# A change to a kernel

A Trainium2 kernel in raw Bass. Each change is traced through the code before it is run; then its result is given, and at the end why.

## The inputs

From the reference program:

~~~python
D_MODEL = 1024
BATCH = 1
SEQ = 512
DEPTH = 2
HEAD_DIM = 64
H_A = D_MODEL // HEAD_DIM
KV_A = 4
G_A = H_A // KV_A
WINDOW_A = 128
BLOCK_A = 128
H_B = D_MODEL // HEAD_DIM
DILATED_GROUPS = ((128, 1), (512, 4), (2048, 16))
N_GROUPS_B = len(DILATED_GROUPS)
BLOCK_B = 64
D_FF = -(-8 * D_MODEL // (3 * 256)) * 256
RMS_EPS = 1e-6
NEG = -1e30
DEPTH_2 = 1
CTX_LEN = 256
GRID_W = 64
H_M = 8
D_HM = 64
W_M = H_M * D_HM
H_R = 8
D_HR = 64
W_R = H_R * D_HR
MIX_W = W_M + W_R
W_LORA = 64
A_LORA = 64
G_LORA = 128
CONV_K = 3
CONV_CH = 2 * W_M + 3 * W_R
SECTION_WIDTHS = (W_M, W_M, W_R, W_R, W_R, W_M, W_M, 4 * H_M, W_LORA, W_LORA, A_LORA, G_LORA)
IN_COLS = sum(SECTION_WIDTHS)
SPLIT_POINTS = tuple(int(v) for v in np.cumsum(SECTION_WIDTHS)[:-1])
CHUNK = 64
N_GROUPS = 4
E_PER_GROUP = 8
N_EXPERTS = N_GROUPS * E_PER_GROUP
TOP_K_IN_GROUP = 2
D_EXPERT = 512
MOE_BLOCK = 256
ALPHA = (2.0 * DEPTH_2) ** 0.25
BETA = (8.0 * DEPTH_2) ** -0.25
DECAY_SCALE = math.exp(-0.5)
def setup_inputs(seed=0):
    out = dict(first_inputs(seed))
    for name, value in second_inputs(seed + 1).items():
        if name != "x":
            out[name + "_2"] = value
    return out
def setup_inputs(seed=0):
    import zlib
    import numpy as np
    out = dict(_drawn_inputs(seed))
    spreads = {}
    factors = {'norm_mix': 3.337,
     'sink_a': 21.344,
     'ctx_2': 3.955,
     'c_ctx_2': 3.542,
     'm_bias_i_2': 14.157,
     'm_bias_f_2': 2.698,
     'm_norm_w_2': 4.641,
     'r_kk_2': 138.409,
     'r_ka_2': 3.158,
     'r_norm_w_2': 4.119,
     'r_norm_b_2': 19.394,
     'ln2_b_2': 2.823,
     'rt_g_b_2': 19.681,
     'rt_e_b_2': 14.563}
    for name, (base, spread) in spreads.items():
        noise = np.random.default_rng([zlib.crc32(name.encode()), seed]).standard_normal(out[name].shape)
        drawn = base * np.exp(spread * noise) if base else spread * noise
        out[name] = jnp.asarray(drawn.astype(out[name].dtype))
    for name, factor in factors.items():
        out[name] = (out[name] * factor).astype(out[name].dtype)
    return out
~~~

## The kernel

This version passes the check below. Parts that the changes do not touch are left out, as marked.

~~~python
from contextlib import ExitStack
import numpy as np
import concourse.bass as bass
from concourse import mybir
F32 = mybir.dt.float32
F32R = mybir.dt.float32r
U32 = mybir.dt.uint32
ALU = mybir.AluOpType
ACT = mybir.ActivationFunctionType
AX = mybir.AxisListType
P = 128
D = 1024
DC = D // P
T = 512
TT = T // P
DH = 64
# ... lines 17 to 35 left out
        self.at, self.split, self.whole_units = 0, 0, 0
# ... lines 37 to 85 left out
def over(eng, count, step, body, least=2):
# ... lines 87 to 94 left out
    pe.matmul(dst, a[0], b[0], start=start, stop=False)
    pe.matmul(dst, a[0], b[1], start=False, stop=False)
    return pe.matmul(dst, a[1], b[0], start=False, stop=stop)
# ... lines 98 to 108 left out
    def __init__(self, ctx, nc, c, x, h, gain, name, columns=0, fresh=False):
        self.c, self.x, self.h, self.gain, self.columns, self.fresh = c, x, h, gain, columns, fresh
# ... lines 111 to 186 left out
        def sb(n, shape, dt=F32):
            return ctx.enter_context(nc.sbuf_tensor(f"{name}_{n}", shape, dt))
# ... lines 189 to 195 left out
        sq = Squares(c, x, squares_of, (squares, added_up))
        gate_done, silu_ready, whole_ready, hidden_hi_ready, hidden_ready, down_done, added = normed.use(rest)
        bank = c.bank
# ... lines 199 to 313 left out
        self.c, self.src, self.parts, self.rows, self.scale, self.shift, self.kept = c, src, parts, rows, scale, shift, kept
# ... lines 315 to 358 left out
    def place(self, act):
        for k in range(DC):
            act.wait_ge(self.scaled, k + 1)
            act.activation(self.src[:, k, :], self.src[:, k, :], ACT.Identity, bias=self.shift(k), scale=self.scale(k)).then_inc(self.placed, 1)
            if k >= 1:
                self.high(act, k - 1)
        self.high(act, DC - 1)
# ... lines 366 to 373 left out
        sq = Squares(c, x, ctx.enter_context(nc.sbuf_tensor(f"{name}_squares", [P, 2, T], F32)), (squared, added_up))
        bank = c.bank
# ... lines 376 to 455 left out
    bank = c.bank
# ... lines 457 to 548 left out
        def sb(n, shape):
            return ctx.enter_context(nc.sbuf_tensor(f"ada_{n}", shape, F32))
# ... lines 551 to 553 left out
        self.spread, self.pick, self.rows = sb("spread", [P, DC, ADA_WIDE]), sb("pick", [P, ADA_WIDE]), sb("rows", [P, self.n_out * P])
# ... lines 555 to 574 left out
        rows = self.rows[:, :].rearrange("p (m q i) -> p q m i", q=ADA_TILES, i=ADA_WIDE)
# ... lines 576 to 594 left out
def attention_stage(nc, c, w, items, name, sink, project=None, modulation=None):
# ... lines 596 to 601 left out
    with ExitStack() as ctx:
        def sb(n, shape):
            return ctx.enter_context(nc.sbuf_tensor(f"{name}_{n}", shape, F32))
# ... lines 605 to 616 left out
        per = project.chunks if project else 0
# ... lines 618 to 634 left out
        def chunks_after(i):
            if not project or i >= N:
                return []
            pair, j = i // in_pair + 1, i % in_pair
# ... lines 639 to 643 left out
        with nc.Block() as block:
# ... lines 645 to 662 left out
            def _(pe):
                def pair_chunk(pair, j, ks=range(DC)):
                    n = pair * per + j
                    if ks[0] == 0:
                        before = n - 1 if n < per else n
# ... lines 668 to 677 left out
                def transposes(i, half):
                    n = 2 * i + half
                    pe.wait_ge(prob_scaled, n + 1)
                    before = n - 2 if DEEP == 2 or i >= N - in_pair + 1 or len(PT(i, half)) == 2 else n - 1
# ... lines 682 to 823 left out
def attention_a_items(q, k_, v, dist, o):
    items = []
    for m in range(DC):
        heads = [m // 4 * 8 + m % 4 + 4 * half for half in range(2)]
        kvs = [m // 4 * 2 + half for half in range(2)]
        rows = [slice(half * DH, (half + 1) * DH) for half in range(2)]
        for b in range(TT):
            first, last = max(0, b - 1), min(TT, b + 2)
# ... lines 832 to 842 left out
        rows = [slice(half * DH, (half + 1) * DH) for half in range(2)]
# ... lines 844 to 855 left out
class ProjectB:
# ... lines 857 to 861 left out
    def copy(self, eng, w, pair, j, done, copied):
        n = pair * self.chunks + j
        if n % 2 == 0:
            eng.wait_ge(done, n // 2 + 1)
        else:
            eng.wait_ge(w.used, w.at + n // 2 + 1)
        src, dst, rstd = self.bank_of(pair, j), self.qk[pair % 2][:, j, :], self.c.rstd[:, :]
        if j != 1:
            src, rstd = (v.rearrange("p (i r) -> p r i", r=4) for v in (src, rstd))
            dst = dst.rearrange("p (r i) -> p r i", r=4)
        if j % 2 == 0:
            eng.scalar_tensor_tensor(out=dst, in0=src, scalar=self.scale[:, pair:pair + 1], in1=rstd, op0=ALU.mult, op1=ALU.mult).then_inc(copied, 1)
        else:
            eng.tensor_tensor(dst, src, rstd, ALU.mult).then_inc(copied, 1)
# ... lines 876 to 948 left out
NH = 8
# ... lines 950 to 974 left out
        self.z, self.sq = room[:, 0:DC, :], room[:, DC:DC + 2, :]
# ... lines 976 to 982 left out
        for to, of in self.loads:
# ... lines 984 to 1048 left out
    def step(ins, wait=True):
# ... lines 1050 to 1056 left out
class Gates:
# ... lines 1058 to 1063 left out
        g.bm, g.rows = self.b, (self.low, self.reset, self.m)
    def use(self, semaphores):
        (self.dve_step, self.neg_ready, self.exp_ready, self.ln_ready, self.pre_ready, self.post_ready, self.turned, self.cleared) = semaphores
    def vector(self, dve):
# ... lines 1068 to 1072 left out
        step = chain_of(dve, self.dve_step)
# ... lines 1074 to 1083 left out
        for side, rev in ((slice(0, 32), False), (slice(32, GR), True)):
# ... lines 1085 to 1096 left out
        for d in range(2):
            side = slice(SIDE[d], SIDE[d] + 8)
# ... lines 1099 to 1123 left out
def project_in_stage(nc, c, w, h, u, pads, entry, gates, constants):
# ... lines 1125 to 1146 left out
    with nc.Block() as block:
# ... lines 1148 to 1163 left out
        def _(pe):
            entry.tensor(pe)
            for n, (kind, m) in enumerate(items):
# ... lines 1167 to 1171 left out
                first = P // 2 if kind == "lf" else 0
                wide = P // 2 if kind in ("la", "li", "lf") else P
# ... lines 1174 to 1195 left out
        def _(act):
# ... lines 1197 to 1204 left out
            for n, (kind, m) in enumerate(items):
# ... lines 1206 to 1224 left out
                elif kind in ("li", "lf"):
                    dst, b = (u.li, u.bias[0:64, 0:1]) if kind == "li" else (u.lf, u.bias[0:64, 1:2])
# ... lines 1227 to 1237 left out
        def _(dve):
            entry.vector(dve)
            for m in range(CONV_CHUNKS):
# ... lines 1241 to 1245 left out
                def weight(dy, dx):
                    col = COLS["conv"] + (3 * dy + dx) * CONV_CHUNKS + m
# ... lines 1248 to 1303 left out
def mlstm_stage(nc, c, u, g, hsum):
    with ExitStack() as ctx:
        def sb(n, shape):
            return ctx.enter_context(nc.sbuf_tensor(f"ml_{n}", shape, F32))
# ... lines 1308 to 1322 left out
        with nc.Block() as block:
# ... lines 1324 to 1393 left out
            def _(dve):
# ... lines 1395 to 1420 left out
                for n, (d, p, t) in enumerate(steps):
# ... lines 1422 to 1437 left out
                    if t >= 2:
                        for q in range(2):
# ... lines 1440 to 1454 left out
                            hs = hsum[:, t - 2, :].rearrange("p (m a e) -> p a m e", a=2, e=DH)[:, q, :, :]
# ... lines 1456 to 1465 left out
LEVELS = 7
def rwkv_prepare_stage(nc, c, u, r, f, rates_of, mask_loads):
    N = 2 * MC
    RB = 2
    with ExitStack() as ctx:
        def sb(n, shape):
            return ctx.enter_context(nc.sbuf_tensor(f"rp_{n}", shape, F32))
# ... lines 1473 to 1482 left out
        sq = early[:, 0:2 * TA].rearrange("p (i t) -> p i t", t=TA)
# ... lines 1484 to 1494 left out
        col = lambda name, m: c.cols[:, COLS[name] + m:COLS[name] + m + 1]
# ... lines 1496 to 1505 left out
        with nc.Block() as block:
            @block.sync
            def _(sp):
# ... lines 1509 to 1511 left out
                for i, (m, d) in enumerate(order):
                    sp.wait_ge(m_done, i + 1)
                    first = ORDER[d][0]
# ... lines 1515 to 1682 left out
            def _(dve):
# ... lines 1684 to 1716 left out
                dve.tensor_copy(heads.rearrange("p m (a q) -> p (m a) q", a=2), c.ident[:, 0:P:16].unsqueeze(2).broadcast_to([P, 2 * MC, DH])).then_inc(heads_ready, 1)
                dve.wait_ge(square_summed, MC)
                dve.tensor_scalar(rn[:, :], c.wide[3][:, 0:TA], 1e-24, None, ALU.max).then_inc(safe_ready, 1)
# ... lines 1720 to 1751 left out
def rwkv_stage(nc, c, r, f, masks, hsum, mixed, mo, room):
    with ExitStack() as ctx:
        def sb(n, shape, dt=F32):
            return ctx.enter_context(nc.sbuf_tensor(f"rw_{n}", shape, dt))
        both = range(2)
        G = [nc.alloc_sbuf_tensor_at("rw_G0", [P, 2, NH, 4 * P], F32, offset=room.ring_at), sb("G1", [P, 2, NH, 4 * P])]
        F = [nc.alloc_sbuf_tensor_at("rw_F0", [P, 2, MC, 4, P], F32, offset=room.x_at), sb("F1", [P, 2, MC, 4, P])]
        X, XT = [sb(f"X{d}", [P, 2, NH, DH]) for d in both], [sb(f"XT{d}", [P, 2, NH, DH]) for d in both]
        full = [sb(f"full{d}", [P, NH, P]) for d in both]
        Q = [sb(f"Q{d}", [P, NH, DH]) for d in both]
        tm = [sb(f"tm{d}", [P, 2, DM]) for d in both]
# ... lines 1763 to 1769 stand in the diff
        fresh = c.semaphores("rw", [f"{n}{d}" for n in names for d in both] + ["norm_step", "var_ready", "root_ready", "normed", "turned", "mixed",
                                                                               "x_taken"])
        loaded = fresh[0:2], fresh[2:4]
        (au_done, filled, x_started, pair_done, pair_masked, xt_started, q_done, q_ready, xx_done, x_ready, diagonal_ready, cleared,
         tm_done, tm_copied, base_done, base_ready, u_done, u_ready, y_done, y_added, gain_done, s2_ready,
         s_ready, baseT_done, baseT_ready) = [fresh[n:n + 2] for n in range(4, 2 * len(names), 2)]
        norm_step, var_ready, root_ready, normed, turned, mixed_ready, x_taken = fresh[2 * len(names):]
        QB, XB, XTB = c.bank[0], c.bank[1], c.bank[2:4]
        side = [c.bank[4:6], c.bank[6:8]]
        half = [slice(0, DH), slice(DH, P)]
        LAST = LEVELS - 1
        def tile(p, d):
# ... lines 1782 to 1787 stand in the diff
            return slice(4 * g, 4 * g + 4)
        def earlier_x(p, k, d, g):
            return SLOTS * ((LAST - 1) * p + k - 1) + 2 * g + d
        def source(d):
            return d
        def by_four(bank, at):
            return bank[:, at:at + 4 * DH].rearrange("p (h t) -> p h t", h=4)
        with nc.Block() as block:
            @block.sync
            def _(sp):
                for p in range(TAT):
                    for d in both:
# ... lines 1800 to 1806 left out
                        sp.dma_start(F[d][:, p % 2, :, :, :], f.scratch[d, tile(p, d)]).then_inc(loaded[p % 2][d], 16)
            @block.gpsimd
            def _(pool):
                def fill(p, d):
                    if p >= 2:
                        pool.wait_ge(xx_done[d], step_no(p - 2, LAST, 1) + 1)
                        pool.wait_ge(diagonal_ready[d], 4 * (p - 1))
                    for y in (X, XT):
                        pool.tensor_copy(y[d][:, p % 2, :, :], masks.ident[:, :].unsqueeze(1).broadcast_to([P, NH, DH])).then_inc(filled[d], 1)
                def diagonal(p, d, g):
                    pool.wait_ge(x_ready[d], step_no(p, LAST - 1, g) + 1)
                    if p >= 1:
                        pool.wait_ge(u_done[d], p)
                    for b in both:
                        pool.tensor_copy(full[d][half[b], group(g), half[b]], XT[d][half[b], p % 2, group(g), :]).then_inc(diagonal_ready[d], 1)
# ... lines 1822 to 1837 left out
            def _(pe):
                def starts(p, d):
                    pe.wait_ge(loaded[p % 2][d], 16 * (p // 2 + 1))
                    if p >= 2:
                        pe.wait_ge(s_ready[d], p)
                    elif p == 1:
                        pe.wait_ge(mixed_ready, MC)
# ... lines 1845 to 1851 stand in the diff
                    if m == 0:
                        pe.wait_ge(x_started[d], 2 * (p + 1))
                    else:
                        pe.wait_ge(pair_masked[d], p * NH + 2 * m)
# ... lines 1856 to 1870 stand in the diff
                        pe.wait_ge(pair_masked[d], p * NH + 4 * g + 4)
                    else:
# ... lines 1873 to 1889 stand in the diff
                        pe.wait_ge(xt_started[d], 4 * p + 2 * g + 2)
                    if n >= 1:
# ... lines 1892 to 1909 stand in the diff
                        for m in range(MC):
                            mm = pe.transpose(side[d][a][:, m * P:(m + 1) * P], F[d][:, p % 2, m, 2 + a, :], c.ident[:, :])
                        mm.then_inc(tm_done[d], 1)
                def chain(p, d, part):
                    t = tile(p, d)
                    pairs_of_heads = [(m, [(a, half[a], slice((2 * m + a) * DH, (2 * m + a + 1) * DH)) for a in both]) for m in range(MC)]
                    if part == 0:
                        if p < TAT - 1:
                            pe.wait_ge(tm_copied[d], 2 * (p + 1))
                        else:
                            pe.wait_ge(pair_masked[d], TAT * NH)
                        pe.wait_ge(s_ready[d], p + 1)
                        for m, heads in pairs_of_heads:
                            ts = slice(m * P, (m + 1) * P)
                            def state(first):
                                for a, rows, hs in heads:
                                    mm = pe.matmul(side[d][0][rows, ts], S[d][rows, m, :], F[d][rows, p % 2, m, 0, :], start=first, stop=not first)
# ... lines 1927 to 1933 stand in the diff
                                values(False)
                            else:
                                values(True)
                                mm = state(False)
# ... lines 1938 to 1943 left out
                    elif part == 2:
                        pe.wait_ge(base_ready[d], p + 1)
                        pe.wait_ge(x_ready[d], step_no(p, LAST, 1) + 1)
# ... lines 1947 to 1954 left out
                    else:
                        pe.wait_ge(u_ready[d], 2 * p + 2)
                        if t >= 2:
                            for m, heads in pairs_of_heads:
                                ts = slice(m * P, (m + 1) * P)
                                def state(first):
                                    for a, rows, hs in heads:
                                        mm = pe.matmul(side[d][0][rows, ts], S[d][rows, m, :], F[d][rows, p % 2, m, 1, :], start=first, stop=not first)
# ... lines 1963 to 1971 stand in the diff
                                    state(True)
                                    mm = corrected(False)
                                else:
                                    corrected(True)
# ... lines 1976 to 1985 left out
                def turn_hidden():
                    pe.wait_ge(normed, TT)
                    for m in range(MC):
                        for t in range(TT):
                            mm = pe.transpose(side[m // 2][m % 2][:, t * P:(t + 1) * P], hsum[:, t, m * P:(m + 1) * P], c.ident[:, :])
# ... lines 1991 to 1993 left out
                for m in range(MC):
                    for d in both:
                        pairs(0, d, m)
                for p in range(TAT):
# ... lines 1998 to 2010 stand in the diff
                                    turn(p - 1, at)
                                elif at in (2, 3):
                                    chain(p - 1, at - 2, 0)
                                elif at in (4, 5):
# ... lines 2015 to 2031 left out
            def _(dve):
                for d in both:
                    dve.memset(S[d][:, :, :], 0.0).then_inc(s_ready[d], 1)
                    dve.memset(full[d][half[1 - source(d)], :, half[source(d)]], 0.0).then_inc(cleared[d], 1)
                def start_x(p, d):
                    dve.wait_ge(au_done[d], p + 1)
                    dve.wait_ge(filled[d], 2 * p + 2)
                    for a in both:
                        dve.copy_predicated(X[d][:, p % 2, a:NH:2, :], masks.level[:, d, 0, :].unsqueeze(1).broadcast_to([P, MC, DH]),
                                            by_four(side[d][a], 0)).then_inc(x_started[d], 1)
# ... lines 2042 to 2060 stand in the diff
                        a = source(d)
                        if p >= 1:
                            dve.wait_ge(u_done[d], p)
                        dve.tensor_copy(full[d][half[a], group(g), half[1 - a]], by_four(XTB[d], 0)[half[a]]).then_inc(x_ready[d], 1)
                def finish(p, d):
# ... lines 2066 to 2076 left out
                    if p < TAT - 1:
                        dve.tensor_tensor(S2[d][:, :, :], S[d][:, :, :], by_four(side[d][1], 0), ALU.add).then_inc(s2_ready[d], 1)
# ... lines 2079 to 2084 left out
                def center_hidden(t):
# ... lines 2086 to 2091 left out
                    dve.tensor_scalar(st[:, t, 1, :], st[:, t, 1, :], 1.0 / DH, LN_EPS, ALU.mult, ALU.add).then_inc(var_ready, 1)
                def scale_hidden(t):
# ... lines 2094 to 2096 left out
                    dve.tensor_tensor(x, x, st[:, t, 3, :].unsqueeze(2).broadcast_to([P, NH, DH]), ALU.mult).then_inc(normed, 1)
# ... lines 2098 to 2132 left out
                grow(TAT - 1, LAST, 1, 1)
# ... lines 2134 to 2136 left out
            def _(act):
                def carry_q(p, k, d, g):
                    n = step_no(p, k, g)
                    act.wait_ge(q_done[d], n + 1)
# ... lines 2141 to 2147 stand in the diff
                        act.copy(tm[d][:, a, :], side[d][a]).then_inc(tm_copied[d], 1)
                def carry(p, d, part):
                    if part == 0:
                        act.wait_ge(baseT_done[d], p + 1)
                        act.copy(baseT[d], side[d][0].rearrange("p (m t) -> p m t", t=P)).then_inc(baseT_ready[d], 1)
                    elif part == 1:
                        act.wait_ge(base_done[d], p + 1)
                        act.copy(base[d][:, :, :], side[d][1].rearrange("p (h e) -> p h e", e=DH)).then_inc(base_ready[d], 1)
                    else:
                        act.wait_ge(u_done[d], p + 1)
                        for a in both:
                            act.copy(U[d][:, group(a), :], by_four(side[d][a], 0)).then_inc(u_ready[d], 1)
                for p in range(TAT):
                    for k in range(1, LEVELS):
                        for s in range(SLOTS):
# ... lines 2163 to 2173 left out
                            elif at in (3, 5, 7, 9):
                                t = at // 2 - 1
                                act.wait_ge(var_ready, t + 1)
                                act.activation(st[:, t, 2, :], st[:, t, 1, :], ACT.Sqrt).then_inc(root_ready, 1)
# ... lines 2178 to 2180 left out
class HeadNorm:
    NAMES = ("hn_heads_ready", "hn_summed", "hn_centered", "hn_squared", "hn_square_summed", "hn_var_ready", "hn_root_ready", "hn_rstd_ready",
             "hn_gain_ready", "hn_spread", "hn_shift_ready", "hn_scaled", "hn_gained", "hn_mixed_ready", "x_back")
    def __init__(self, ctx, nc, c, mixed, g, bonus):
        self.c, self.g, self.bonus = c, g, bonus
        self.y = [mixed[:, MC + m, :] for m in range(MC)]
        self.sq, self.gain = (ctx.enter_context(nc.sbuf_tensor(f"hn_{n}", [P, MC, T], F32)) for n in ("sq", "gain"))
        self.rstd = ctx.enter_context(nc.sbuf_tensor("hn_rstd", [P, T], F32))
# ... lines 2189 to 2194 left out
    def col(self, name, m):
        return self.c.cols[:, COLS[name] + m:COLS[name] + m + 1]
# ... lines 2197 to 2255 left out
        self.step = chain_of(dve, self.norm_step)
# ... lines 2257 to 2270 left out
def route_stage(nc, c, w, o, x, kept, g, bonus, rows, hT, consts, loads, route, tokens):
    NR = E_GROUPS + EXPERTS
    rt, rt_bias, iota, earlier, pairs = consts
    with ExitStack() as ctx:
        def sb(n, shape, dt=F32):
            return ctx.enter_context(nc.sbuf_tensor(f"rt_{n}", shape, dt))
# ... lines 2277 to 2279 left out
        eg, sums, group = sb("eg", [P, TT, E_GROUPS]), sb("sums", [P, TT, 8]), sb("group", [P, TT])
# ... lines 2281 to 2296 left out
        before, total = counts[:, 0:TT * EXPERTS], counts[:, TT * EXPERTS:]
# ... lines 2298 to 2520 left out
def experts_stage(nc, c, w, route, tokens, pair_rows, rows_of, rows_loaded):
    ALL = U_EXPERT * EXPERTS
    base = w.at
    with ExitStack() as ctx:
        def sb(n, shape, dt=F32):
            return ctx.enter_context(nc.sbuf_tensor(f"ex_{n}", shape, dt))
        w_hi, w_lo = [sb(f"w_hi{i}", [P, UNIT], F32R) for i in range(RING)], [sb(f"w_lo{i}", [P, UNIT], F32R) for i in range(RING)]
        rows, results = route.tokens, sb("results", [P, 2, D])
# ... lines 2529 to 2538 left out
        GATE, UP, DOWN, XT, HT = c.bank[0], c.bank[1], c.bank[2:4], c.wide[2], c.bank[6]
# ... lines 2540 to 2735 left out
        def sb(n, shape):
            return ctx.enter_context(nc.sbuf_tensor(f"tail_{n}", shape, F32))
        both, x = sb("both", [P, TT, 2, D]), route.normed
# ... lines 2739 to 2783 left out
class Bag:
    pass
def second_block(nc, c, w, a, x, mod, mod1, mod_rows, ctx_parts, out, upto, dump):
    with ExitStack() as block_ctx:
        def sb(n, shape, dt=F32):
            return block_ctx.enter_context(nc.sbuf_tensor(n, shape, dt))
        c.same = sb("same", [P, P])
# ... lines 2791 to 2797 left out
        def at(part, which=0, plus=False):
            return lambda k: (mod1 if plus else mod)[:, part * DC + k, which:which + 1]
        with ExitStack() as mixer_ctx:
            def sm(n, shape, dt=F32):
                return mixer_ctx.enter_context(nc.sbuf_tensor(n, shape, dt))
# ... lines 2803 to 2816 left out
            with ExitStack() as in_ctx:
                def si(n, shape, dt=F32):
                    return in_ctx.enter_context(nc.sbuf_tensor(n, shape, dt))
# ... lines 2820 to 2822 left out
                with ExitStack() as m_ctx:
                    def smm(n, shape, dt=F32):
                        return m_ctx.enter_context(nc.sbuf_tensor(n, shape, dt))
# ... lines 2826 to 2830 left out
                    with ExitStack() as p_ctx:
                        def sp_(n, shape, dt=F32):
                            return p_ctx.enter_context(nc.sbuf_tensor(n, shape, dt))
# ... lines 2834 to 2854 left out
                    g.sc = nc.alloc_sbuf_tensor_at("ml_sc", [P, 4, 4, P], F32, offset=c.ring_at)
                    g.hout = raw[:, 2 * DM:3 * DM].rearrange("p (i e t) -> p i e t", i=2, t=DH)
                    g.qi, g.decay = view(4096, 2 * MC, T).rearrange("p (d m) t -> p d m t", d=2), smm("decay", [P, 2, MC, TAT])
                    g.ktm = view(8192, TAT, DM)
                    g.kw, g.expo = view(2048, 2, DM), view(3072, 8, P).rearrange("p (i e) t -> p i e t", i=2)
                    gates_stage(nc, c, u, g, [(r.lowrank[:, :, :], a["lowrank"])])
# ... lines 2861 to 2870 stand in the diff
                rwkv_prepare_stage(nc, c, u, r, f, a["rates"], masks.loads)
            with ExitStack() as r_ctx:
                rwkv_stage(nc, c, r, f, masks, hsum, mixed, u.mo, c)
            if upto == 8:
# ... lines 2875 to 2877 left out
            hT, rows = late[:, 8192:8192 + 2 * D].rearrange("p (i k t) -> p i k t", i=2, t=P), Bag()
# ... lines 2879 to 2884 left out
        rows, rows_loaded = Bag(), nc.alloc_semaphore("tail_rows_loaded")
        rows.gate, rows.scale, rows.shift = [sb(f"tail_row_{n}", [P, D])[:, :] for n in ("g2", "ln2_g", "ln2_b")]
# ... lines 2887 to 2892 left out
COLS = {}
def columns(names):
    at = 0
    for n, wide in names:
# ... lines 2897 to 2903 left out
def first_block(nc, c, w, a, x, mod, mod1, mod_rows, ctx_parts, upto, dump):
    with ExitStack() as first:
        h = tuple(first.enter_context(nc.sbuf_tensor(n, [P, DC, T], F32R)) for n in ("h_hi", "h_lo"))
        w.hi = [first.enter_context(nc.sbuf_tensor(f"unit_hi{i}", [P, UNIT], F32R)) for i in range(2)]
        c.rstd, c.squares = (first.enter_context(nc.sbuf_tensor(n, [P, T], F32)) for n in ("rstd", "squares"))
        c.rstd_columns = first.enter_context(nc.sbuf_tensor("rstd_columns", [P, 2, TT], F32))
        with ExitStack() as layer:
            def sl(n, shape):
                return layer.enter_context(nc.sbuf_tensor(n, shape, F32))
            q, k_, v, o = sl("q_a", [P, DC, T]), sl("k_a", [P, 2, T]), sl("v_a", [P, TT, 2 * P]), sl("o_a", [P, DC, T])
            dist, sink, scale = sl("dist_a", [P, 3 * P]), sl("sink", [P, HEADS]), sl("q_scale_a", [P, DC])
            cond, ada_b, ctx_in = sl("cond", [P, DC, 2]), sl("ada_b", [P, 6 * DC]), sl("ctx_in", [P, DC, CTX])
            project_a_stage(nc, c, w, h, x, a["x"], a["ident"], COLS["norm_mix0"], q, k_, v, (scale[:, :], a["q_scale_a"]),
                            [(dist[:, :], a["dist_a"]), (sink[:, :], a["sink"].partition_broadcast(P)), (cond[:, :, :], a["cond"]),
                             (ada_b[:, :], a["ada_b"]), (ctx_in[:, :, :], a["ctx"])])
            with ExitStack() as m_ctx:
                modulation = Modulation(m_ctx, nc, c, w, cond[:, :, :], ada_b[:, :], mod, mod1)
                attention_stage(nc, c, w, attention_a_items(q, k_, v, dist, o), "att_a", sink, modulation=modulation)
            parts = [layer.enter_context(nc.sbuf_tensor(f"ctx_{n}", [P, DC, CTX], F32R)) for n in ("hi", "lo")]
            context = ContextNorm(c, ctx_in, parts, layer.enter_context(nc.sbuf_tensor("ctx_rows", [P, 3, CTX], F32)),
                                  lambda k: mod1[:, DC + k, 1:2], lambda k: mod[:, k, 1:2], ctx_parts)
            out_stage(nc, c, w, o, h, x, "out_a", context=context)
        if upto == 1:
            return dump(x)
        rows = [(mod_rows[n].rearrange("(k p) -> p k", p=P), source[:, part * DC:(part + 1) * DC, 0])
                for n, source, part in ((GATE1, mod, 2), (SHIFT2, mod, 3), (SCALE2, mod1, 4), (GATE2, mod, 5))]
        ffn_stage(nc, c, w, h, x, COLS["norm_ffn0"], "ffn0", rows=rows)
        if upto == 2:
            return dump(x)
        with ExitStack() as layer:
            def sl(n, shape, dt=F32):
                return layer.enter_context(nc.sbuf_tensor(n, shape, dt))
            v = sl("v_b", [P, 3, TT, D])
            kept, o = nc.dram_tensor("x_kept", [P, DC, T], F32, kind="Internal").ap(), x
            qk = [sl(f"qk{i}", [P, 6, T]) for i in range(2)]
            dist, scale = sl("dist_b", [P, TT, T + 2 * P], mybir.dt.bfloat16), sl("q_scale_b", [P, DC])
            values_b_stage(nc, c, w, h, x, COLS["norm_mix1"], v,
                           (dist[:, :, :], a["dist_b"]), [(scale[:, :], a["q_scale_b"]), (kept, x[:, :, :])])
            attention_stage(nc, c, w, attention_b_items(qk, v, dist, o), "att_b", None, ProjectB(c, h, qk, scale))
            out_stage(nc, c, w, o, h, x, "out_b", kept=kept)
        if upto == 3:
            return dump(x)
        ffn_stage(nc, c, w, h, x, COLS["norm_ffn1"], "ffn1", COLS["norm_final"], ahead=0)
        if upto == 4:
            return dump(x)
        return True
def program(nc, a, out, upto=99, dump=None):
    with ExitStack() as ctx:
        def sb(n, shape, dt=F32):
            return ctx.enter_context(nc.sbuf_tensor(n, shape, dt))
# ... lines 2954 to 2960 left out
        c.wide = [ctx.enter_context(nc.psum_tensor(f"wide{i}", [P, 1024], F32)) for i in range(4)]
        c.bank = [c.wide[i // 2][:, i % 2 * 512:(i % 2 + 1) * 512] for i in range(8)]
# ... lines 2963 to 2982 left out
        mod_rows = nc.dram_tensor("mod_rows", [4, D], F32, kind="Internal").ap()
        ctx_parts = [nc.dram_tensor(n, [P, DC, CTX], F32, kind="Internal").ap() for n in ("normed_ctx_hi", "normed_ctx_lo")]
# ... lines 2985 to 3013 left out
        for half in range(2):
# ... lines 3015 to 3023 left out
    at = np.cumsum([0, DM, DM, DM, DM, DM, DM, DM, 4 * NH, 64, 64, 64, P])
# ... lines 3025 to 3049 left out
def query_scales():
    heads_a = [[m // 4 * 8 + m % 4 + 4 * half for half in range(2)] for m in range(DC)]
    heads_b = [[2 * m + half for half in range(2)] for m in range(DC)]
    return [np.repeat(np.array([[DH ** -0.5 / -slopes()[h] for h in hs] for hs in heads], np.float32).T, DH, 0) for heads in (heads_a, heads_b)]
def mixer_constants():
    pair = np.zeros((P, 8, P), np.float32)
    for d in range(2):
        for h in range(NH):
            pair[SIDE[d] + h, d * MC + h // 2, h % 2 * DH:h % 2 * DH + DH] = 1
    i = np.arange(P)
    same = (i[:, None] // DH == i[None, :] // DH).astype(np.float32)
# ... lines 3061 to 3067 stand in the diff
    since = [np.concatenate([u_.astype(np.float32) - u_[:, mid:mid + 1], u_[:, mid:mid + 1], whole], 1) for u_, mid in zip(upto, (DH - 1, DH))]
    level = np.zeros((P, 2, LEVELS - 1, P), np.uint32)
    for k in range(LEVELS - 1):
        in_block = i[:, None] >> (k + 1) == i[None, :] >> (k + 1)
        high, low = i[:, None] >> k & 1, i[None, :] >> k & 1
        level[:, 0, k, :] = in_block & (high == 1) & (low == 0)
        level[:, 1, k, :] = in_block & (high == 0) & (low == 1)
# ... lines 3075 to 3085 left out
    of = lambda name: i[name + "_2"][0].reshape(-1)
# ... lines 3087 to 3129 left out
~~~

## The check

Each version is built for the chip and then run in the instruction-level simulator with its race detector on. The run must end, and the outputs must be finite and agree with the reference within bounds. A version can fail by a data race, a semaphore race, a deadlock, NaN or inf, wrong values, a read of memory that it has not written, or a refusal by the build. The simulator fills memory that was never written with NaN and refuses most reads of bytes that still belong to an earlier tile.

## Change 1, to the kernel above

~~~diff
--- before.py
+++ after.py
@@ -1763,7 +1763,8 @@
         base, U = [sb(f"base{d}", [P, NH, DH]) for d in both], [sb(f"U{d}", [P, NH, DH]) for d in both]
         baseT = [base[d][:, :, :].rearrange("p h e -> p (h e)").rearrange("p (m t) -> p m t", t=P) for d in both]
         S, S2 = [sb(f"S{d}", [P, MC, DH]) for d in both], [sb(f"S2{d}", [P, MC, DH]) for d in both]
-        sq, st = base[0][:, :, :].rearrange("p h e -> p (h e)"), sb("st", [P, TT, 4, NH])
+        sq = base[0][:, :, :].rearrange("p h e -> p (h e)")
+        st = U[0][:, 0:2, :].rearrange("p i (t h) -> p (i t h)", h=NH).rearrange("p (t n h) -> p t n h", t=TT, n=4)
         names = ("loaded0", "loaded1", "au_done", "filled", "x_started", "pair_done", "pair_masked", "xt_started", "q_done", "q_ready",
                  "xx_done", "x_ready", "diagonal_ready", "cleared", "tm_done", "tm_copied", "base_done", "base_ready", "u_done",
                  "u_ready", "y_done", "y_added", "gain_done", "s2_ready", "s_ready", "baseT_done", "baseT_ready")
@@ -1782,6 +1783,20 @@
             return ORDER[d][p]
         def place(h):
             return h % 2 * 4 + h // 2
+        def crossed(h):
+            return h % 4 != 3
+        def home(h, b):
+            return half[1 - b] if crossed(h) else half[b]
+        def col(h, i, wide=1):
+            at = (i if crossed(h) else (i - 1) % 4) * P
+            return slice(at, at + wide * P)
+        def straight_x(d):
+            return XTB[d][:, 4 * DH:5 * DH]
+        def straight_q(d):
+            return XTB[d][:, 5 * DH:6 * DH]
+        def first_block(h, b):
+            at = col(h, 0).start + b * DH
+            return slice(at, at + DH)
         def step_no(p, k, g):
             return 2 * (LAST * p + k - 1) + g
         def group(g):
@@ -1845,7 +1860,7 @@
                     for h in range(NH):
                         rows, m = half[h % 2], h // 2
                         for b in both:
-                            mm = pe.matmul(side[d][h % 2][half[1 - b], m * DH:(m + 1) * DH], F[d][rows, p % 2, m, 0, half[b]],
+                            mm = pe.matmul(side[d][h % 2][home(h, b), m * DH:(m + 1) * DH], F[d][rows, p % 2, m, 0, half[b]],
                                            F[d][rows, p % 2, m, 2, half[b]], start=True, stop=True)
                     mm.then_inc(au_done[d], 1)
                 def pairs(p, d, m):
@@ -1856,15 +1871,15 @@
                     for h in (2 * m, 2 * m + 1):
                         rows = half[h % 2]
                         for b in both:
-                            pe.matmul(side[d][h % 2][half[1 - b], 0:P], F[d][rows, p % 2, m, 2, half[b]], F[d][rows, p % 2, m, 0, :], start=True, stop=True)
+                            pe.matmul(side[d][h % 2][home(h, b), col(h, 0)], F[d][rows, p % 2, m, 2, half[b]], F[d][rows, p % 2, m, 0, :], start=True, stop=True)
                     for h in (2 * m, 2 * m + 1):
                         rows = half[h % 2]
-                        pe.matmul(side[d][h % 2][:, P:2 * P], F[d][rows, p % 2, m, 2, :], F[d][rows, p % 2, m, 1, :], start=True, stop=True)
+                        pe.matmul(side[d][h % 2][:, col(h, 1)], F[d][rows, p % 2, m, 2, :], F[d][rows, p % 2, m, 1, :], start=True, stop=True)
                     for h in (2 * m, 2 * m + 1):
                         rows = half[h % 2]
                         ar = F[d][rows, p % 2, m, 0:2, :].rearrange("p a t -> p (a t)")
-                        pe.matmul(side[d][h % 2][:, 2 * P:4 * P], F[d][rows, p % 2, m, 3, :], ar, start=True, stop=True).then_inc(pair_done[d], 1)
-                def q_step(p, k, d, g):
+                        pe.matmul(side[d][h % 2][:, col(h, 2, 2)], F[d][rows, p % 2, m, 3, :], ar, start=True, stop=True).then_inc(pair_done[d], 1)
+                def q_waits(p, k, d, g):
                     n = step_no(p, k, g)
                     if k == 1:
                         pe.wait_ge(x_started[d], 2 * (p + 1))
@@ -1873,17 +1888,20 @@
                         pe.wait_ge(x_ready[d], step_no(p, k - 1, g) + 1)
                     if n + d >= 1:
                         pe.wait_ge(q_ready[1 - d], n + d)
-                    for e in range(4):
-                        h = 4 * g + e
-                        dst = QB[:, e * DH:(e + 1) * DH]
-                        if k < LAST:
-                            for b in both:
-                                mm = pe.matmul(dst[half[b]], G[d][half[1 - b], p % 2, h, half[b]], X[d][half[1 - b], p % 2, h, :], start=True, stop=True)
-                        else:
-                            a = source(d)
-                            mm = pe.matmul(dst[half[1 - a]], G[d][half[1 - a], p % 2, h, half[1 - a]], X[d][half[1 - a], p % 2, h, :], start=True, stop=True)
-                    mm.then_inc(q_done[d], 1)
-                def xx_step(p, k, d, g):
+                def q(p, k, d, g, e):
+                    h = 4 * g + e
+                    dst = QB[:, e * DH:(e + 1) * DH] if crossed(h) else straight_q(d)
+                    if k < LAST:
+                        for b in both:
+                            mm = pe.matmul(dst[half[b]], G[d][home(h, b), p % 2, h, first_block(h, b)], X[d][home(h, b), p % 2, h, :], start=True, stop=True)
+                    else:
+                        a = source(d)
+                        mm = pe.matmul(dst[half[1 - a]], G[d][home(h, a), p % 2, h, first_block(h, 1 - a)], X[d][home(h, a), p % 2, h, :], start=True, stop=True)
+                    return mm
+                def straight_waits(p, k, d, g):
+                    if step_no(p, k, g) >= 1:
+                        pe.wait_ge(x_ready[d], step_no(p, k, g))
+                def xx_waits(p, k, d, g):
                     n = step_no(p, k, g)
                     pe.wait_ge(q_ready[d], n + 1)
                     if k == 1:
@@ -1892,18 +1910,55 @@
                         pe.wait_ge(x_ready[d], n)
                     if k < LAST and earlier_x(p, k, d, g) >= 1:
                         pe.wait_ge(x_taken, earlier_x(p, k, d, g))
+                def xt(p, k, d, g, e):
+                    h = 4 * g + e
+                    dst = XTB[d][:, e * DH:(e + 1) * DH]
+                    if k < LAST:
+                        for b in both:
+                            mm = pe.matmul(dst[half[b]], Q[d][half[b], h, :], XT[d][half[b], p % 2, h, :], start=True, stop=True)
+                    else:
+                        a = source(d)
+                        mm = pe.matmul(dst[half[a]], Q[d][half[1 - a], h, :], XT[d][half[1 - a], p % 2, h, :], start=True, stop=True)
+                    return mm
+                def x(p, k, d, g, e):
+                    h = 4 * g + e
+                    dst = XB[:, e * DH:(e + 1) * DH] if crossed(h) else straight_x(d)
+                    for b in both:
+                        mm = pe.matmul(dst[home(h, b)], XT[d][half[b], p % 2, h, :], Q[d][half[b], h, :], start=True, stop=True)
+                    return mm
+                def q_step(*step):
+                    q_waits(*step)
+                    straight_waits(*step)
                     for e in range(4):
-                        h = 4 * g + e
-                        x, xt = XB[:, e * DH:(e + 1) * DH], XTB[d][:, e * DH:(e + 1) * DH]
-                        if k < LAST:
-                            for b in both:
-                                pe.matmul(xt[half[b]], Q[d][half[b], h, :], XT[d][half[b], p % 2, h, :], start=True, stop=True)
-                            for b in both:
-                                mm = pe.matmul(x[half[1 - b]], XT[d][half[b], p % 2, h, :], Q[d][half[b], h, :], start=True, stop=True)
-                        else:
-                            a = source(d)
-                            mm = pe.matmul(xt[half[a]], Q[d][half[1 - a], h, :], XT[d][half[1 - a], p % 2, h, :], start=True, stop=True)
-                    mm.then_inc(xx_done[d], 1)
+                        mm = q(*step, e)
+                    mm.then_inc(q_done[step[2]], 1)
+                def xx_step(*step):
+                    xx_waits(*step)
+                    for e in range(4):
+                        mm = xt(*step, e)
+                        if step[1] < LAST:
+                            mm = x(*step, e)
+                    mm.then_inc(xx_done[step[2]], 1)
+                def q_and_xx(step, before):
+                    if step[1] == LAST or before[1] == LAST:
+                        q_step(*step)
+                        xx_step(*before)
+                        return
+                    q_waits(*step)
+                    q(*step, 0)
+                    xx_waits(*before)
+                    xt(*before, 0)
+                    x(*before, 0)
+                    xt(*before, 3)
+                    q(*step, 1)
+                    xt(*before, 1)
+                    x(*before, 1)
+                    straight_waits(*step)
+                    q(*step, 3)
+                    q(*step, 2).then_inc(q_done[step[2]], 1)
+                    xt(*before, 2)
+                    x(*before, 3)
+                    x(*before, 2).then_inc(xx_done[before[2]], 1)
                 def turn(p, d):
                     pe.wait_ge(pair_masked[d], min(p + 2, TAT) * NH)
                     for a in both:
@@ -1927,7 +1982,7 @@
                                 return mm
                             def values(first):
                                 for a, rows, hs in heads:
-                                    mm = pe.matmul(side[d][0][rows, ts], r.vtm[:, t, hs], G[d][:, p % 2, 2 * m + a, 2 * P:3 * P], start=first, stop=not first)
+                                    mm = pe.matmul(side[d][0][rows, ts], r.vtm[:, t, hs], G[d][:, p % 2, 2 * m + a, col(2 * m + a, 2)], start=first, stop=not first)
                                 return mm
                             if m % 2 == 0:
                                 state(True)
@@ -1963,9 +2018,9 @@
                                     return mm
                                 def corrected(first):
                                     for a, rows, hs in heads:
-                                        pe.matmul(side[d][0][rows, ts], r.vtm[:, t, hs], G[d][:, p % 2, 2 * m + a, 3 * P:4 * P], start=first, stop=False)
+                                        pe.matmul(side[d][0][rows, ts], r.vtm[:, t, hs], G[d][:, p % 2, 2 * m + a, col(2 * m + a, 3)], start=first, stop=False)
                                     for a, rows, hs in heads:
-                                        mm = pe.matmul(side[d][0][rows, ts], U[d][:, place(2 * m + a), :], G[d][:, p % 2, 2 * m + a, P:2 * P],
+                                        mm = pe.matmul(side[d][0][rows, ts], U[d][:, place(2 * m + a), :], G[d][:, p % 2, 2 * m + a, col(2 * m + a, 1)],
                                                        start=False, stop=not first)
                                     return mm
                                 if m % 2 == 0:
@@ -1998,13 +2053,14 @@
                     for k in range(1, LEVELS):
                         for s in range(SLOTS):
                             d, g = s % 2, s // 2
-                            q_step(p, k, d, g)
                             if s >= 1:
-                                xx_step(p, k, (s - 1) % 2, (s - 1) // 2)
+                                q_and_xx((p, k, d, g), (p, k, (s - 1) % 2, (s - 1) // 2))
                             elif k >= 2:
-                                xx_step(p, k - 1, 1, 1)
+                                q_and_xx((p, k, d, g), (p, k - 1, 1, 1))
                             elif p >= 1:
-                                xx_step(p - 1, LAST, 1, 1)
+                                q_and_xx((p, k, d, g), (p - 1, LAST, 1, 1))
+                            else:
+                                q_step(p, k, d, g)
                             at = SLOTS * (k - 1) + s
                             if p >= 1:
                                 if at in (0, 1):
@@ -2042,19 +2098,24 @@
                 def mask_pairs(p, d, m):
                     for h in (2 * m, 2 * m + 1):
                         dve.wait_ge(pair_done[d], p * NH + h + 1)
-                        dve.tensor_tensor(G[d][:, p % 2, h, :], side[d][h % 2], masks.pair[:, d, :], ALU.mult).then_inc(pair_masked[d], 1)
+                        dve.tensor_tensor(G[d][:, p % 2, h, :], side[d][h % 2], masks.pair[:, d, 0:4 * P] if crossed(h) else masks.pair[:, d, P:5 * P],
+                                          ALU.mult).then_inc(pair_masked[d], 1)
                     if m % 2 == 1:
                         g = m // 2
                         dve.wait_ge(pair_masked[d], p * NH + 4 * g + 4)
                         for b in both:
-                            dve.copy_predicated(XT[d][half[b], p % 2, group(g), :],
-                                                masks.level[half[1 - b], 1 - d, 0, :].unsqueeze(1).broadcast_to([DH, 4, DH]),
-                                                G[d][half[1 - b], p % 2, group(g), half[b]]).then_inc(xt_started[d], 1)
+                            dve.copy_predicated(XT[d][half[b], p % 2, 4 * g + 3, :], masks.level[half[b], 1 - d, 0, :],
+                                                G[d][half[b], p % 2, 4 * g + 3, first_block(3, b)])
+                        for b in both:
+                            dve.copy_predicated(XT[d][half[b], p % 2, 4 * g:4 * g + 3, :],
+                                                masks.level[half[1 - b], 1 - d, 0, :].unsqueeze(1).broadcast_to([DH, 3, DH]),
+                                                G[d][half[1 - b], p % 2, 4 * g:4 * g + 3, half[b]]).then_inc(xt_started[d], 1)
                 def grow(p, k, d, g):
                     dve.wait_ge(xx_done[d], step_no(p, k, g) + 1)
                     if k < LAST:
-                        dve.copy_predicated(X[d][:, p % 2, group(g), :], masks.level[:, d, k, :].unsqueeze(1).broadcast_to([P, 4, DH]),
-                                            by_four(XB, 0)).then_inc(x_taken, 1)
+                        dve.copy_predicated(X[d][:, p % 2, 4 * g:4 * g + 3, :], masks.level[:, d, k, :].unsqueeze(1).broadcast_to([P, 3, DH]),
+                                            by_four(XB, 0)[:, 0:3]).then_inc(x_taken, 1)
+                        dve.copy_predicated(X[d][:, p % 2, 4 * g + 3, :], masks.level[:, d, k, :], straight_x(d))
                         dve.copy_predicated(XT[d][:, p % 2, group(g), :], masks.level[:, 1 - d, k, :].unsqueeze(1).broadcast_to([P, 4, DH]),
                                             by_four(XTB[d], 0)).then_inc(x_ready[d], 1)
                     else:
@@ -2141,7 +2202,8 @@
                     if n >= 2:
                         act.wait_ge(xx_done[d], n - 1)
                     rows = slice(0, P) if k < LAST else half[1 - source(d)]
-                    act.copy(Q[d][rows, group(g), :], by_four(QB, 0)[rows]).then_inc(q_ready[d], 1)
+                    act.copy(Q[d][rows, 4 * g:4 * g + 3, :], by_four(QB, 0)[rows, 0:3])
+                    act.copy(Q[d][rows, 4 * g + 3, :], straight_q(d)[rows]).then_inc(q_ready[d], 1)
                 def carry_turned(p, d):
                     for a in both:
                         act.wait_ge(tm_done[d], 2 * p + a + 1)
@@ -2861,10 +2923,10 @@
                     mlstm_stage(nc, c, u, g, hsum)
                     if upto == 7:
                         return dump(hsum)
-                masks, wide = Bag(), 2 * 4 * P + 2 * (LEVELS - 1) * DH + DH
+                masks, wide = Bag(), 2 * 5 * P + 2 * (LEVELS - 1) * DH + DH
                 masks_at = (nc.sbuf_base + nc.sbuf_bytes_remaining - 4 * wide) // 32 * 32
-                masks.pair = nc.alloc_sbuf_tensor_at("pair_mask", [P, 2, 4 * P], F32, offset=masks_at)
-                masks.level = nc.alloc_sbuf_tensor_at("level_mask", [P, 2, LEVELS - 1, DH], U32, offset=masks_at + 4 * 2 * 4 * P)
+                masks.pair = nc.alloc_sbuf_tensor_at("pair_mask", [P, 2, 5 * P], F32, offset=masks_at)
+                masks.level = nc.alloc_sbuf_tensor_at("level_mask", [P, 2, LEVELS - 1, DH], U32, offset=masks_at + 4 * 2 * 5 * P)
                 masks.ident = nc.alloc_sbuf_tensor_at("half_ident", [P, DH], F32, offset=masks_at + 4 * (wide - DH))
                 masks.loads = [(masks.ident[:, :], a["half_ident"]), (masks.level[:, :, :, :], a["level_mask"]), (masks.pair[:, :, :], a["pair_mask"])]
                 r.a, r.kh, r.kmod = u.conv[:, 0:MC, :], u.conv[:, MC:2 * MC, :], u.conv[:, 3 * MC:4 * MC, :]
@@ -3061,7 +3123,7 @@
     before = [i[:, None] < i[None, :], i[:, None] > i[None, :]]
     upto = [b | np.eye(P, dtype=bool) for b in before]
     never = np.stack([np.where(u_, 0, -1e30) for u_ in upto], 1).astype(np.float32)
-    pair_mask = np.stack([np.concatenate([np.roll(b, DH, 0), u_, b, u_], 1) for b, u_ in zip(before, upto)], 1).astype(np.float32)
+    pair_mask = np.stack([np.concatenate([np.roll(b, DH, 0), u_, b, u_, b], 1) for b, u_ in zip(before, upto)], 1).astype(np.float32)
     token = P * np.arange(TT)[None, :, None] + i[:, None, None] + np.zeros((1, 1, 2), int)
     pairs = np.stack([token, 2 * token + np.arange(2)], 3).transpose(0, 2, 1, 3).astype(np.float32) + 1
     whole = np.ones((P, 1), bool)
~~~

### Trace

1. Hunks in order.
- 1763: `st` becomes a view of `U[0]`. `sq` stays on `base[0]`.
- 1782: new helpers. `crossed(h)` is false for h=3 and 7. `home` gives partition halves and `col`/`first_block` give columns of G. `straight_x` and `straight_q` are columns 256:320 and 320:384 of `XTB[d]` (banks 2, 3).
- 1845, 1856: `au` and `pairs` outputs in the `side` banks are moved for h=3,7.
- 1873 to 1910: Q and XX steps are split into waits and single-head matmuls. `q_and_xx` interleaves them.
- 1927, 1963: readers of G use `col`.
- 1998: the main loop calls `q_and_xx`.
- 2042: `mask_pairs` and `grow` are split three heads plus one.
- 2141: the ACT copy of Q is split the same way.
- 2861, 3061: the pair mask has five blocks instead of four.

2. G layout. For h=3, `col` gives i=0 -> 384:512, i=1 -> 0:128, i=2 -> 128:256, i=3 -> 256:384. `col(h, 2, 2)` is 128:384, so the four sections tile 512 columns exactly. The mask is `[roll b, u_, b, u_, b]`. Slice P:5P is `[u_, b, u_, b]`: section 1 gets `u_`, 2 gets `b`, 3 gets `u_`, 0 gets unrolled `b`. Section 0 for h=3 is written to `home(h, b)` = `half[b]`, so unrolled is right. For crossed heads, slice 0:4P equals the old mask. The readers `values` (section 2) and `corrected` (3 and 1) follow `col`. Closed.

3. Is X stored consistently? `au` writes the A product to `home(h, b)`. X starts from a half identity, equal in both halves if its name holds, and `start_x` copies with the same partitions. `q` contracts `G[home(h,b)]` with `X[home(h,b)]` and gives `half[b]`. `x` writes `dst[home(h, b)]`, and `grow` copies partition for partition. At LAST with a=0 and h=3, `G[half[0], ..., 448:512]` has s in half 0 and t in half 1, and the output is `half[1]`. For h=0, `home(0,0)` is `half[1]` with columns 64:128, which is the old expression. Values agree. The level mask must be the same in both halves: it depends on `i >> k` within blocks of at most 64 rows for k up to 5, so rows r and r+64 need the same 64-column pattern. The slicing of `level` to DH columns is left out, but crossed heads already needed the row-swapped form and XT the natural one.

4. XT start. For h=4g+3, `G[half[b], ..., first_block(3, b)]` has s and t in half b, and goes to `XT[half[b]]`. The mask is on `half[b]`. Both SBUF inputs start in the same quadrant, so the Trainium skill's VectorE hang clause for differing quadrants is not met. `xt_started` still rises by 2 per group, matching `4 * p + 2 * g + 2`. The two extra copies have no increment, but stand before the counted copies on the same engine. The skill's VectorE page has a following DVE op, if it is held, issue only after the pipe empties, and its measured stale read concerns a dependent next DVE op. Here the consumer is PE, after two further copies.

5. Does `straight_q(d)` collide in bank 2+d? Take a middle trip p=0, k=2, s=2: step=(0,2,0,1), n=3; before=(0,2,1,0), its n=2. PE first passes `q_ready[1] >= 3`, since n+d=3, so ACT has emptied QB. It writes QB head 0, then passes `q_ready[0] >= 3` and `x_ready[0]`, `x_taken`, or rather the indices must be for d=1.

6. Correction to step 5: s=2 gives d=0, g=1. So step d=0, n=3, and before is d=1, g=0, n=2. `q_waits` needs `q_ready[1] >= 3`. `xx_waits(before)` needs `q_ready[1] >= 3`, `x_ready[1] >= 2`, `x_taken >= 4*1+1 = 5`. Then xt goes to bank 3 and x to XB. `straight_waits` needs `x_ready[0] >= 3`, meaning that `grow` n=0,1,2 on d=0 finished reading bank 2. Only then is `q(*step, 3)` written in bank 2. ACT reads it after `q_done[0]`, which sits on `q(*step, 2)`, issued after q 3. MATMULs complete in program order, so that increment covers head 3. PE's remaining writes (xt 2, x 3, x 2) go to bank 3 and XB, not bank 2 or QB. The next PE write in bank 2 is xt of n=3, behind `q_ready[0] >= 4`, which now sits on ACT's second copy. That covers both ACT reads, since the ACT queue is strict FIFO. Closed.

7. `straight_x`. `grow` reads XB (`x_taken`), then `straight_x(d)`, then XTB with `x_ready[d]`. Early `x_taken` frees only XB, and it frees only bank 1. Bank 2+d is re-entered by PE only after `x_ready[d]`, at q 3 of the next step (wait n) or at xt (wait n). Closed by the order of the three DVE copies.

8. Different row tiles in one bank and quadrant? Crossed q: rows `half[1-b]`, output `half[b]`, in QB. Crossed x: rows `half[b]`, output `half[1-b]`, in XB. Those banks get only crossed pairs for k<LAST. Bank XTB gets xt, straight q and straight x, all rows `half[b]` to output `half[b]`. So each quadrant of each bank sees one row tile. At LAST, q 3 runs from `half[a]` to `half[1-a]` of XTB[d], while xt LAST runs from `half[1-a]` to `half[a]`: other quadrants. `q_and_xx` falls back to separate steps there, and waits on `x_ready[d]` and `q_ready[d]` part these from earlier writes. The `side` writes in `au` and `pairs` use row tile h%2 and bank h%2 as before. All these matmuls have start=True with nothing accumulated, so cleared bits harm nothing.

9. Does the tighter wait close a cycle? Global slot s now waits in q for `grow` of slot s-2. That grow needs xx of s-2, issued in slot s-1, before slot s. In the LAST path `q_step` runs `straight_waits` before `xx_step(before)`, but that waits only on s-2, not on `before`. First trips: n=0 for both directions skips the wait. At p=1, k=1, s=0: n=12, `x_ready[0] >= 12` is reached by (0,LAST,1) on d=0, whose xx was issued at s=3. The DVE loop itself is left out. Its tail `grow(TAT-1, LAST, 1, 1)` fits a DVE order one slot behind, which contains no need for PE slot s before grow(s-2).

10. `st` in `U[0]`: 2*64 = 128 floats = 4*4*8, contiguous. Uses: `center_hidden`, ACT Sqrt at slots 3, 5, 7, 9, and `scale_hidden`, whose `normed` increment is its last read. PE waits `normed` TT in `turn_hidden`, and `starts(1)` waits `mixed_ready`. The first U write is ACT's `carry` part 2, after `u_done[0] >= 1`, from chain(0), run in p=1. `base[0]`, already shared with `sq`, is rewritten earlier than U. Ordered through PE.

11. Q WAR: ACT waits `xx_done[d] >= n - 1`, covering xx of n-2, the same group. In the interleaved path `xx_done` sits on `x(*before, 2)`, the last matmul. For LAST `mm` is xt of e=3. X read by q is finished before `xx_done` of its own step. Closed.

12. Space. The mask grows by 1024 bytes per partition and `st` gives back 512 in `rwkv_stage`. Total room is not printed, so no sum can be formed. The level offset `4 * 2 * 5 * P` and `wide` agree with the five blocks, and the ident offset follows `wide`. Whether the DRAM declaration takes the array's shape is left out. Local `col`, `first_block`, `x`, `q` shadow nothing in the printed lines of their scope.

13. No fault follows from the printed code. The riskiest new access is `straight_q(d)` in the bank that DVE reads in `grow`; `pe.wait_ge(x_ready[d], step_no(p, k, g))` closes it. The leftover risk is the unprinted space total and the hidden DVE schedule. The forecast is a pass.

Verdict before the run: it passes the check (chance of passing: 84 in 100).

### Result

The version passed the check. It also gave the right result on a Trainium2 chip.

## Why change 1 passed

A near version failed with a data race:

~~~text
PsumBankConflict: PSUM bank conflict (core 0): PE WRITE(wide0) and the earlier PE WRITE(wide0) both use PSUM bank 0, partitions 0-31, and nothing orders them: the earlier instruction is PE instruction #9161 and engine PE is only synchronized with PE instructions through #9140. PSUM collision: two Tensor Engine matmuls from different row tiles (stationary operands at SBUF partitions 64 and 0, tiling mode 64x64) write the same PSUM bank quadrant (partitions 0-63 and 0-63) without ordering. The PE array runs different row tiles of one tiling mode concurrently; on trn2 this is NRT error 1004 (PSUM_COLLISION) at 4 or more fp32 columns per matmul and silently wrong sums at 1-2 columns.
[cut]
~~~

From that version to this one (the hunks that bear on the fault; 3 others are left out):

~~~diff
--- before.py
+++ after.py
@@ -1791,4 +1791,8 @@
             at = (i if crossed(h) else (i - 1) % 4) * P
             return slice(at, at + wide * P)
+        def straight_x(d):
+            return XTB[d][:, 4 * DH:5 * DH]
+        def straight_q(d):
+            return XTB[d][:, 5 * DH:6 * DH]
         def first_block(h, b):
             at = col(h, 0).start + b * DH
@@ -1887,5 +1891,5 @@
                 def q(p, k, d, g, e):
                     h = 4 * g + e
-                    dst = QB[:, e * DH:(e + 1) * DH]
+                    dst = QB[:, e * DH:(e + 1) * DH] if crossed(h) else straight_q(d)
                     if k < LAST:
                         for b in both:
@@ -1895,4 +1899,7 @@
                         mm = pe.matmul(dst[half[1 - a]], G[d][home(h, a), p % 2, h, first_block(h, 1 - a)], X[d][home(h, a), p % 2, h, :], start=True, stop=True)
                     return mm
+                def straight_waits(p, k, d, g):
+                    if step_no(p, k, g) >= 1:
+                        pe.wait_ge(x_ready[d], step_no(p, k, g))
                 def xx_waits(p, k, d, g):
                     n = step_no(p, k, g)
@@ -1916,5 +1923,5 @@
                 def x(p, k, d, g, e):
                     h = 4 * g + e
-                    dst = XB[:, e * DH:(e + 1) * DH]
+                    dst = XB[:, e * DH:(e + 1) * DH] if crossed(h) else straight_x(d)
                     for b in both:
                         mm = pe.matmul(dst[home(h, b)], XT[d][half[b], p % 2, h, :], Q[d][half[b], h, :], start=True, stop=True)
@@ -1939,15 +1947,16 @@
                     q_waits(*step)
                     q(*step, 0)
-                    q(*step, 3)
                     xx_waits(*before)
                     xt(*before, 0)
                     x(*before, 0)
+                    xt(*before, 3)
                     q(*step, 1)
-                    xt(*before, 3)
                     xt(*before, 1)
                     x(*before, 1)
+                    straight_waits(*step)
+                    q(*step, 3)
                     q(*step, 2).then_inc(q_done[step[2]], 1)
+                    xt(*before, 2)
                     x(*before, 3)
-                    xt(*before, 2)
                     x(*before, 2).then_inc(xx_done[before[2]], 1)
                 def turn(p, d):
~~~

The easiest place to break was the row tile behind each PSUM write. For k < LAST a crossed head's Q reads stationary rows `half[1-b]` and writes `half[b]`. Head 3 or 7 reads `half[b]` and writes the same `half[b]`.

The near version sent both kinds to QB, which is bank 0 in `wide0`. Its `q_and_xx` issued `q(*step, 0)` and then `q(*step, 3)` with no wait between them. The message reports a conflict of that kind: stationary operands at partitions 64 and 0, both writing partitions 0-63 of bank 0. It names no source lines, but `q_step`, which runs before any `q_and_xx`, also issues heads 2 and 3 back to back, and with the near version's `dst` both go to QB, so that pair comes first.

The deciding rule is in the message and on the PSUM skill page: matmuls from different row tiles of one tiling mode must not write one bank and quadrant unordered. Disjoint columns do not help.

The passing line is `dst = QB[:, e * DH:(e + 1) * DH] if crossed(h) else straight_q(d)`, with its twin for `straight_x(d)`. Bank `XTB[d]` then holds only `half[b]` to `half[b]` products for k < LAST. `straight_waits` keeps `q(*step, 3)` behind the previous `grow` reads of that bank. The matching XB conflict does not appear in the printed part of the message, which shows bank 0 only.

The trace in hindsight. The forecast was right. Step 8 decided it, by listing row tile and output half for QB, XB and XTB. Steps 6 and 7 add the ordering against ACT and DVE. Step 5 is false in "passes `q_ready[0] >= 3` and `x_ready[0]`": for before=(0,2,1,0) the waits are `q_ready[1] >= 3`, `x_ready[1] >= 2` and `x_taken >= 5`, as step 6 then says. Step 12 is too wide in saying that the local names shadow nothing: the local `first_block` hides the module's function `first_block`, which is harmless because no printed line of `rwkv_stage` calls that function. Steps 3, 9, 10 and 12 leaned partly on left-out lines: the level mask's slicing, the DVE loop, the U reuse order and the space total. The pass settles those for the simulator and the build, and the chip run gave the right result.

To carry over. When a change moves some heads' matmul operands to the other partition half, list stationary row half, output half and bank for each matmul, and check that unordered writes of one tiling mode to one bank and quadrant share a row tile. If a head is moved to another bank, check the waits against that bank's readers too.
